# A change to a kernel

A Trainium2 kernel in raw Bass. Each change is traced through the code before it is run; then its result is given, and at the end why.

## The inputs

From the reference program:

~~~python
D_MODEL = 1024
BATCH = 1
SEQ = 256
DEPTH = 2
DEC_BATCH = 8
DEC_SEQ = 4
PAST_LEN = 2048
PAGE_SIZE = 128
CHUNK = 128
A_GROUPS = 8
A_GROUP_DIM = 128
D_A = A_GROUPS * A_GROUP_DIM
D_B = D_MODEL
CONV_W = 31
N_MEM = 256
M_HEADS = 4
M_HEAD_DIM = 256
D_M = M_HEADS * M_HEAD_DIM
PEER_HEADS = 8
PEER_KEY_DIM = 128
PEER_HALF = PEER_KEY_DIM // 2
N_KEYS = 128
N_EXPERTS = N_KEYS * N_KEYS
PEER_TOPK = 16
PEER_BLOCK = 256
EPS = 1e-6
SPLITS = [D_A, 2 * D_A, 2 * D_A + D_B, 2 * D_A + 2 * D_B, 2 * D_A + 2 * D_B + D_M,
          2 * D_A + 2 * D_B + D_M + D_MODEL, 2 * D_A + 2 * D_B + D_M + 2 * D_MODEL]
D_IN = 2 * D_A + 2 * D_B + D_M + 3 * D_MODEL
kernel_name = 'hybrid_sgu_conformer_peer_decoder_step'
_drawn_inputs = setup_inputs
def setup_inputs(seed: int = 0) -> dict:
    key = jax.random.key(seed)
    ks = iter(jax.random.split(key, 40))
    f32 = jnp.float32
    def nrm(shape, scale):
        return jax.random.normal(next(ks), shape, f32) * scale
    def gain(shape):
        return 1.0 + 0.05 * jax.random.normal(next(ks), shape, f32)
    return {
        'x_prompt': nrm((BATCH, SEQ, D_MODEL), 1.0),
        'x_sample': nrm((DEC_BATCH, DEC_SEQ, D_MODEL), 1.0),
        'mem_prompt': nrm((BATCH, N_MEM, D_MODEL), 1.0),
        'cache_mem_k': nrm((DEPTH, DEC_BATCH, N_MEM, M_HEADS, M_HEAD_DIM), 1.0),
        'cache_mem_v': nrm((DEPTH, DEC_BATCH, N_MEM, M_HEADS, M_HEAD_DIM), 1.0),
        'state_conv': nrm((DEPTH, DEC_BATCH, CONV_W - 1, D_B), 0.5),
        'norm_mix_g': gain((DEPTH, D_MODEL)),
        'w_in': nrm((DEPTH, D_MODEL, D_IN), D_MODEL ** -0.5),
        'a_ln_g': gain((DEPTH, D_A)),
        'a_ln_b': nrm((DEPTH, D_A), 0.02),
        'a_ws': nrm((DEPTH, A_GROUPS, CHUNK, CHUNK), 0.5 * CHUNK ** -0.5),
        'a_bs': gain((DEPTH, A_GROUPS, CHUNK)),
        'b_conv_w': nrm((DEPTH, CONV_W, D_B), CONV_W ** -0.5),
        'b_conv_b': nrm((DEPTH, D_B), 0.02),
        'b_ln_g': gain((DEPTH, D_B)),
        'b_ln_b': nrm((DEPTH, D_B), 0.02),
        'mem_norm_g': gain((DEPTH, D_MODEL)),
        'w_mem_k': nrm((DEPTH, D_MODEL, D_M), D_MODEL ** -0.5),
        'w_mem_v': nrm((DEPTH, D_MODEL, D_M), D_MODEL ** -0.5),
        'w_o_a': nrm((DEPTH, D_A, D_MODEL), D_A ** -0.5),
        'w_o_b': nrm((DEPTH, D_B, D_MODEL), D_B ** -0.5),
        'w_o_m': nrm((DEPTH, D_M, D_MODEL), D_M ** -0.5),
        'w_out': nrm((DEPTH, D_MODEL, D_MODEL), 0.5 * D_MODEL ** -0.5),
        'norm_ffn_g': gain((DEPTH, D_MODEL)),
        'peer_wq': nrm((DEPTH, D_MODEL, PEER_HEADS * PEER_KEY_DIM), D_MODEL ** -0.5),
        'peer_keys': nrm((DEPTH, PEER_HEADS, 2, N_KEYS, PEER_HALF), PEER_HALF ** -0.5),
        'peer_u': nrm((DEPTH, N_EXPERTS, D_MODEL), D_MODEL ** -0.5),
        'peer_v': nrm((DEPTH, N_EXPERTS, D_MODEL), (PEER_HEADS * PEER_TOPK) ** -0.5),
        'final_norm_g': gain((D_MODEL,)),
    }
def setup_inputs(seed=0):
    import zlib
    import numpy as np
    out = dict(_drawn_inputs(seed))
    spreads = {}
    factors = {'a_ln_b': 2.787,
     'a_bs': 4.172,
     'b_conv_b': 4.812,
     'b_ln_g': 3.731,
     'b_ln_b': 8.0,
     'norm_ffn_g': 3.812}
    for name, (base, spread) in spreads.items():
        noise = np.random.default_rng([zlib.crc32(name.encode()), seed]).standard_normal(out[name].shape)
        drawn = base * np.exp(spread * noise) if base else spread * noise
        out[name] = __import__('jax').numpy.asarray(drawn.astype(out[name].dtype))
    for name, factor in factors.items():
        out[name] = (out[name] * factor).astype(out[name].dtype)
    return out
~~~

## The kernel

This version passes the check below. Parts that the changes do not touch are left out, as marked.

~~~python
from contextlib import ExitStack
import numpy as np
import concourse.bass as bass
from concourse import mybir
F32 = mybir.dt.float32
U32 = mybir.dt.uint32
ALU = mybir.AluOpType
ACT = mybir.ActivationFunctionType
AX = mybir.AxisListType
P = 128
DEPTH = 2
D = 1024
KB = D // P
T_S = 32
NSEQ, DSEQ = 8, 4
TILES = 3
CONV_W = 31
PAST = CONV_W - 1
M = 256
HEADS, HD = 4, 256
EPS = 1e-6
PH, NK, TOPK = 8, 128, 16
NEXP = NK * NK
NEG = -3.0e38
PORTIONS = 2 * DEPTH
COLS = (P, P + T_S)
TB = ((0,), (1, 2))
GROUPS = (4, 5)
STEPS = (8, 10)
FIRST = [sum(STEPS[i % 2] for i in range(m)) for m in range(PORTIONS + 1)]
NSTEP = FIRST[PORTIONS]
PAIRS = 8
SLOTS = 5
SCORE_SLOTS = 10
GROUP = []
for _m in range(PORTIONS):
    _t = [(2, P, 0)] if _m % 2 else []
    _t += [(_m % 2, 32 * _j, 32 * _j) for _j in range(4)]
    GROUP += [(_m,) + _g for _g in _t]
def items(m):
    if m % 2 == 0:
        kinds = [("glu", 8), ("mk", 4), ("mv", 4), ("q", 4), ("va", 4), ("mg", 0, 8), ("ua", 4), ("mg", 8, 24),
                 ("out", 4), ("ffn", 1), ("wq", 4), ("keys", 1)]
    else:
        kinds = [("glu", 8), ("q", 4), ("ck", 8), ("va", 4), ("cv", 8), ("mg", 0, 8), ("ua", 4), ("mg", 8, 24),
                 ("out", 4), ("ffn", 1), ("wq", 4), ("keys", 1)]
    return [(m, k[0], i) for k in kinds for i in range(*k[1:])]
ITEMS = [it for m in range(PORTIONS) for it in items(m)]
ITEM = {it: n for n, it in enumerate(ITEMS)}
RING = 4
WKIND = [("glu", 8), ("mk", 4), ("mv", 4), ("q", 4), ("va", 4), ("ua", 4), ("mg", 24), ("out", 4), ("wq", 4)]
WROW = {}
for _k, _c in WKIND:
    for _i in range(_c):
        WROW[_k, _i] = len(WROW)
NW = len(WROW)
PER = dict(
# ... lines 58 to 70 left out
RUN = ("ids", "cmax", "gexp", "scaled", "dots", "gel", "diag", "v_used", "xrep", "xadd")
def at(name, m, k):
    return sum(PER[name][i % 2] for i in range(m)) + k
def freed(m, kind, i):
    nt = len(TB[m % 2])
    name, k = {"glu": ("pe_glu", 2 * i + 2), "mk": ("pe_mk", 2 * i + 2), "mv": ("pe_mv", 2 * i + 2), "q": ("pe_q", 2 * i + 2),
               "ck": ("pe_sk", i + 1), "va": ("pe_va", nt * (i + 1)), "cv": ("pe_so", i + 1), "mg": ("pe_mg", 2 * i + 2),
               "ua": ("pe_ua", 2 * i + 2), "out": ("pe_out", nt * (i + 1)), "ffn": ("xfrow", nt), "wq": ("pe_wq", 2 * i + 2),
               "keys": ("pe_sc", STEPS[m % 2])}[kind]
    return name, at(name, m, k)
def parts(p):
    h = (3.6, 4.4)[p]
    out = [("tr", 6)] + [(f"glu{c}", h) for c in range(8)]
    if p == 0:
        out += [(f"mk{i}", 6.9) for i in range(4)] + [(f"mv{i}", 6.9) for i in range(4)]
    out += [(f"q{i}", h) for i in range(4)] + [(f"at{i}", 4) for i in range(8)]
    if p:
        out += [(f"sk{n}", 2.5) for n in range(8)]
    out += [(f"va{i}", (3.5, 6.9)[p]) for i in range(4)]
    if p:
        out += [("pts", 3)] + [(f"sv{n}", 2.5) for n in range(8)] + [("ot", 3)]
    out += [(f"mg{i}", h) for i in range(8)] + [(f"ua{i}", h) for i in range(4)] + [(f"sg{i}", 2.5) for i in range(4)]
    out += [(f"mg{i}", h) for i in (8, 9)] + [("csum", 4)] + [(f"mg{i}", h) for i in (10, 11, 12)] + [("csq", 5)]
    out += [(f"mg{i}", h) for i in range(13, 24)] + [(f"out{i}", (3.5, 6.9)[p]) for i in range(4)]
    out += [("tr2", 12)] + [(f"wq{i}", h) for i in range(4)] + [(f"sc{k}", 1) for k in range(STEPS[p])]
    return out
PLACE = []
for _p in range(2):
    _at, _place = 0.0, {}
    for _name, _cost in parts(_p):
        _place[_name] = _at
        _at += _cost
    _place["end"] = _at
    PLACE.append(_place)
LEAD, TAIL = 2, 14
def reach(m, u):
    last = PAIRS * STEPS[(m - 1) % 2] - TAIL
    return PLACE[m % 2]["end"] * (u - LEAD) / (last - LEAD) if u < last else 1e9
def stepper(work):
    head = [next(work, None)]
    def upto(limit):
        while head[0] is not None and head[0] <= limit:
            head[0] = next(work, None)
    return upto
def build(nc, x_in, consts_in, mem_in, cache_in, state_in, w_in, small_in, rows_in, ffn_in, fing_in, ws_in, wss_in, bs_in,
          keys_in, uv_in, y_out, memk_out, memv_out, convp_out, convs_out, vn_out):
    with ExitStack() as ctx:
        def sb(name, shape, dt=F32):
            return ctx.enter_context(nc.sbuf_tensor(name, shape, dt))
        def sem(name):
            return ctx.enter_context(nc.semaphore(name))
        S = {name: sem("s_" + name) for name in tuple(PER) + RUN}
        w_landed = [sem(f"w_landed{i}") for i in range(RING)]
        uv_landed = [sem(f"uv_landed{i}") for i in range(SLOTS)]
        x_landed = [sem(f"x_landed{t}") for t in range(TILES)]
        consts_landed, small_landed, rows_landed = sem("consts_landed"), sem("small_landed"), sem("rows_landed")
        mem_landed, state_landed, ws_landed, kv_landed = sem("mem_landed"), sem("state_landed"), sem("ws_landed"), sem("kv_landed")
        fing_landed, y_rows = sem("fing_landed"), sem("y_rows")
        kv_stored, conv_stored, vn_stored, y_stored = sem("kv_stored"), sem("conv_stored"), sem("vn_stored"), sem("y_stored")
        sq_y, ms_y, rt_y = sem("sq_y"), sem("ms_y"), sem("rt_y")
        uv_region = sb("uv", [P, 2 * SLOTS * 2 * D])
        uvbuf = [uv_region[:, 2 * D * i:2 * D * (i + 1)] for i in range(2 * SLOTS)]
# ... lines 133 to 136 left out
        ident, ones = consts[:, 0:P], consts[:, P:2 * P]
# ... lines 138 to 143 left out
        def feature(name):
            return sb(name, [P, KB, COLS[1]])
        xnT, yMA, yB, merged = feature("xnT"), feature("yMA"), feature("yB"), feature("merged")
        merged_flat = merged[:, :, :].rearrange("p c t -> p (c t)")
        prob = [merged_flat[:, M * i:M * (i + 1)] for i in range(2)]
        probT = [merged_flat[:, M * (2 + i):M * (3 + i)] for i in range(2)]
# ... lines 150 to 182 left out
        def cut(n):
            taken[0] += n
            return pick[:, taken[0] - n:taken[0]]
# ... lines 186 to 201 left out
        ab_u = idx_u[:, 80:112]
        bank = [ctx.enter_context(nc.psum_tensor(f"bank{i}", [P, 512], F32)) for i in range(8)]
        vbank, B = bank[0:2], bank[2:8]
        block = ctx.enter_context(nc.Block())
        ROWS = (P, T_S)
        def landed(m, kind, i):
            n = ITEM[m, kind, i]
            return w_landed[n % RING], 16 * (n // RING + 1)
        def buf(m, kind, i):
            return ring[ITEM[m, kind, i] % RING]
        @block.sync
        def _(sp):
            def load(m, kind, i):
                n = ITEM[m, kind, i]
                l = m // 2
                if n >= RING:
                    name, k = freed(*ITEMS[n - RING])
                    sp.wait_ge(S[name], k)
                to = ring[n % RING]
                if kind == "ffn":
                    sp.dma_start(to[:, 0:D], ffn_in[P * l:P * (l + 1), :]).then_inc(w_landed[n % RING], 16)
                elif kind == "keys":
                    sp.dma_start(to, keys_in[P * l:P * (l + 1), :]).then_inc(w_landed[n % RING], 16)
                elif kind in ("ck", "cv"):
                    r = 2 * NSEQ * l + (NSEQ if kind == "cv" else 0) + i
                    sp.dma_start(to, cache_in[P * r:P * (r + 1), :]).then_inc(w_landed[n % RING], 16)
                else:
                    r = NW * l + WROW[kind, i]
                    sp.dma_start(to, w_in[P * r:P * (r + 1), :]).then_inc(w_landed[n % RING], 16)
            sp.dma_start(x[:, 0], x_in[:, 0]).then_inc(x_landed[0], 16)
            sp.dma_start(consts[:, :], consts_in).then_inc(consts_landed, 16)
            for m in range(PORTIONS):
# ... lines 234 to 241 left out
                for n, it in enumerate(items(m)):
# ... lines 243 to 246 left out
                        if m == 0:
                            sp.dma_start(x[:, 1], x_in[:, 1]).then_inc(x_landed[1], 16)
                            sp.dma_start(x[0:T_S, 2], x_in[0:T_S, 2]).then_inc(x_landed[2], 16)
                    if p == 1 and n == 0:
                        sp.wait_ge(S["pe_mv"], at("pe_mv", m, 0))
                        sp.dma_start(ext_s_flat, state_in[rows_l, :]).then_inc(state_landed, 16)
                    if p == 1 and n == 4:
                        sp.wait_ge(S["pe_xt"], at("pe_xt", m, 3))
                        sp.wait_ge(kv_stored, 32 * (l + 1))
                        sp.dma_start(phase[:, 0:2 * D], memk_out[rows_l, :]).then_inc(kv_landed, 16)
                        sp.dma_start(phase[:, 2 * D:4 * D], memv_out[rows_l, :]).then_inc(kv_landed, 16)
                    load(*it)
                    kind, i = it[1:]
                    if p == 1 and (kind, i) == ("q", 3):
                        sp.wait_ge(S["glu"], at("glu", m, 8))
                        sp.dma_start(convp_out[rows_l, :].rearrange("p (c t) -> p c t", c=KB),
                                     ext_p[:, :, P:P + PAST]).then_inc(conv_stored, 16)
                        sp.dma_start(convs_out[rows_l, :], ext_s_flat).then_inc(conv_stored, 16)
                    if p == 0 and (kind, i) == ("va", 0):
                        sp.wait_ge(S["kt"], at("kt", m, 8))
# ... lines 267 to 269 left out
                    if (kind, i) == (("va", 3), ("ck", 3))[p]:
                        sp.wait_ge(S["pe_o"], at("pe_o", m, 4))
                        sp.wait_ge(kv_stored, 32 * (l + 1))
                        sp.dma_start(phase[:, 2 * D:4 * D], rows_in[rows_l, :]).then_inc(rows_landed, 16)
                    if (kind, i) == ("mg", 5):
                        sp.wait_ge(S["ln_done"], at("ln_done", m, 1 + p))
                        sp.dma_start(wsT, ws_in[rows_l, :].rearrange("p (g t) -> p g t", g=KB)).then_inc(ws_landed, 16)
                        if p:
                            sp.dma_start(wsS, wss_in[T_S * l:T_S * (l + 1), :].rearrange("p (g t) -> p g t", g=KB)).then_inc(ws_landed, 16)
                            sp.dma_start(vn_out[T_S * l:T_S * (l + 1), :], vn[1]).then_inc(vn_stored, 16)
            sp.wait_ge(S["pe_sc"], at("pe_sc", PORTIONS, 0))
            sp.dma_start(fing, fing_in).then_inc(fing_landed, 16)
            sp.wait_ge(y_rows, 1)
# ... lines 283 to 292 left out
        def _(pool):
            def gather(t):
                s, k, b = t // PAIRS, t % PAIRS, t % SLOTS
                pool.wait_ge(S["ids"], s + 1)
                if t >= SLOTS:
                    pool.wait_ge(S["v_used"], t - SLOTS + 1)
                for i in range(2):
                    c = 16 * (s % 2) + 2 * k + i
                    nc.gpsimd.indirect_dma_start(
                        out=uvbuf[2 * b + i], out_offset=None, in_=uv_in,
                        in_offset=bass.IndirectOffsetOnAxis(ap=ids[:, c:c + 1], axis=0),
                    ).then_inc(uv_landed[b], 16)
            def mixing(m):
                l, p = m // 2, m % 2
                place = PLACE[p]
                yield place["tr"]
                if m:
                    pool.wait_ge(S["conv"], at("conv", m, 0))
                if p == 0:
                    if m:
                        pool.wait_ge(conv_stored, 32 * l)
                    nc.gpsimd.memset(ext_p[:, :, 0:PAST], 0.0).then_inc(S["head"], 1)
                else:
                    pool.wait_ge(S["glu"], at("glu", m, 0))
                    nc.gpsimd.tensor_copy(ext_p[:, :, 0:PAST], ext_p[:, :, P:P + PAST]).then_inc(S["head"], 1)
                if p:
                    yield place["at3"]
                    pool.wait_ge(S["conv_s"], at("conv_s", m, 1))
                    pool.wait_ge(conv_stored, 32 * (l + 1))
                    nc.gpsimd.memset(ext_s_flat[:, 0:256 * NSEQ], 0.0).then_inc(S["seq_zero"], 1)
                    pool.wait_ge(S["seq_zero"], at("seq_zero", m, 1))
                    pool.wait_ge(S["q"], at("q", m, 8))
                    nc.gpsimd.tensor_copy(seqz_own, yMA[:, :, P:P + T_S].rearrange("p b (n t) -> p n b t", n=NSEQ)).then_inc(S["qz"], 1)
                    yield place["pts"]
                    pool.wait_ge(S["pe_sk"], at("pe_sk", m, NSEQ))
                    pool.wait_ge(S["pt_s"], at("pt_s", m, 1))
                    nc.gpsimd.tensor_copy(seqz_own, probT[0].rearrange("p (b n t) -> p n b t", b=8, n=NSEQ)).then_inc(S["pz"], 1)
                yield place["mg0"]
                pool.wait_ge(rows_landed, 16 * (m + 1))
                for t in range(1 + p):
                    r = ROWS[t]
                    pool.wait_ge(S["ln_norm"], at("ln_norm", m, t + 1))
                    nc.gpsimd.tensor_tensor(vn[t], vn[t], a_ln_g[0:r], ALU.mult).then_inc(S["ln_g"], 1)
                    pool.wait_ge(S["ln_g"], at("ln_g", m, t + 1))
                    nc.gpsimd.tensor_tensor(vn[t], vn[t], a_ln_b[0:r], ALU.add).then_inc(S["ln_done"], 1)
                yield place["mg7"]
                pool.wait_ge(ws_landed, 48 * l + (48 if p else 16))
                nc.gpsimd.affine_select(out=wsT, in_=wsT, compare_op=ALU.is_ge, fill=0.0, base=0,
                                        pattern=[[0, KB], [1, P]], channel_multiplier=-1).then_inc(S["ws_masked"], 1)
                if p:
                    nc.gpsimd.affine_select(out=wsS, in_=wsS, compare_op=ALU.is_ge, fill=0.0, base=0,
                                            pattern=[[0, KB], [1, T_S]], channel_multiplier=-1).then_inc(S["ws_masked"], 1)
            stepper(mixing(0))(1e9)
            for t in range(SLOTS):
                gather(t)
            for m in range(PORTIONS):
                mix = stepper(mixing(m + 1)) if m + 1 < PORTIONS else None
                for u in range(PAIRS * STEPS[m % 2]):
                    t = PAIRS * FIRST[m] + u
                    if t + SLOTS < PAIRS * NSTEP:
                        gather(t + SLOTS)
                    if mix:
                        mix(reach(m + 1, u - 1))
        @block.scalar
        def _(act):
            def A(out, in_, func, name, bias=0.0, scale=1.0, accum=None):
                ins = nc.scalar.activation(out, in_, func, bias=bias, scale=scale, **({} if accum is None else {"accum_out": accum}))
                return ins.then_inc(S[name], 1)
            def mixing(m):
                l, p = m // 2, m % 2
# ... lines 363 to 405 left out
                def weigh(h):
                    act.wait_ge(S["nm"], at("nm", m, h + 1))
                    if h >= 2:
                        act.wait_ge(S["pe_pt"], at("pe_pt", m, h - 1))
                    A(prob[h % 2], B[2 + h % 2][:, 0:M], ACT.Exp, "pexp", bias=nmax[:, h % 2:h % 2 + 1], scale=HD ** -0.5,
                      accum=rsum[:, h % 2:h % 2 + 1])
                def turned(h):
                    act.wait_ge(S["pe_pt"], at("pe_pt", m, h + 1))
                    if h >= 2:
                        act.wait_ge(S["pe_o"], at("pe_o", m, h - 1))
                    A(probT[h % 2], B[0][:, 0:M], ACT.Copy, "pt")
                def mixed(h):
                    act.wait_ge(S["pe_o"], at("pe_o", m, h + 1))
                    A(yMA[:, 2 * h:2 * h + 2, 0:P], B[4 + h % 2][:, 0:256].rearrange("p (c t) -> p c t", c=2), ACT.Copy, "o")
                yield place["at0"]
# ... lines 421 to 444 left out
                for i in range(4):
# ... lines 446 to 450 left out
                    if p:
                        act.wait_ge(S["pe_va"], at("pe_va", m, 2 * i + 2))
                        for g in range(4):
                            ins = nc.scalar.activation(vn[1][:, 256 * i + 64 * g:256 * i + 64 * (g + 1)],
                                                       B[4 + i % 2][32 * g:32 * (g + 1), 0:64], ACT.Gelu)
                        ins.then_inc(S["va"], 1)
                act.wait_ge(S["lnv"], at("lnv", m, 1))
                for t in range(1 + p):
                    r = ROWS[t]
                    A(lrt[0:r, t:t + 1], lnv[0:r, t:t + 1], ACT.Sqrt, "rt_ln")
                if p:
                    yield place["pts"]
                    act.wait_ge(S["pe_pts"], at("pe_pts", m, 1))
                    act.wait_ge(S["pe_o"], at("pe_o", m, 3))
                    A(probT[0], B[0][:, 0:M], ACT.Copy, "pt_s")
                    yield place["sv7"]
                    act.wait_ge(S["pe_so"], at("pe_so", m, NSEQ))
                    A(osel, B[1][:, 0:256], ACT.Copy, "osel")
                    yield place["ot"]
                    act.wait_ge(S["pe_ot"], at("pe_ot", m, 1))
                    A(yMA[:, :, P:P + T_S].rearrange("p (h d) t -> p h d t", h=HEADS),
                      B[0][:, 0:256].rearrange("p (d h t) -> p h d t", d=2, h=HEADS), ACT.Copy, "o_s")
                def gates(first, last):
                    for c in range(first, last):
                        yield place[f"mg{c}"]
                        act.wait_ge(S["pe_mg"], at("pe_mg", m, 2 * c + 1))
                        if c >= 2:
                            act.wait_ge(S["mg"], at("mg", m, c - 1))
                        A(sg[:, c % 2, 0:nt], B[c % 2][:, 0:nt], ACT.Tanh, "gsig", scale=0.5)
                yield from gates(0, 8)
# ... lines 481 to 528 left out
            def repeat_rows(gg, i):
                m, t, _, r0 = GROUP[gg]
                if i == 0:
                    act.wait_ge(S["xfrow"], at("xfrow", m + 1, 0))
                    if gg >= 2:
                        act.wait_ge(S["dots"], 2 * PAIRS * (gg - 1))
                ins = nc.scalar.activation(xrep[gg % 2][32 * i:32 * (i + 1), :], xnf[1 if t == 2 else 0][r0:r0 + 32], ACT.Copy)
                if i == 3:
                    ins.then_inc(S["xrep"], 1)
            def gate_exp(s):
                act.wait_ge(S["cmax"], s + 1)
                A(gexp, cand_v, ACT.Exp, "gexp", bias=ncmax, accum=gsum)
            def diags(t):
                s, k = t // PAIRS, t % PAIRS
                act.wait_ge(S["gel"], t + 1)
                act.wait_ge(S["scaled"], 2 * s + k // 4 + 1)
                if t >= 4:
                    act.wait_ge(S["v_used"], t - 3)
                for i in range(2):
                    c = 2 * k + i
                    ins = nc.scalar.activation(diag[:, t % 4, i], gated_fold[:, c], ACT.Copy, scale=gel[:, 16 * (s % 2) + c:16 * (s % 2) + c + 1])
                ins.then_inc(S["diag"], 1)
            def final(t, j):
                r = T_S if t == 2 else P
                act.wait_ge(S["pe_sc"], at("pe_sc", PORTIONS, 0))
                act.wait_ge(S["xadd"], (sum(GROUPS[i % 2] for i in range(PORTIONS - 1)), sum(GROUPS[i % 2] for i in range(PORTIONS - 1)) + 1,
                                        len(GROUP))[j])
                nc.scalar.activation(y_rows_buf[t], x[0:r, t], ACT.Square, accum_out=ssq[0:r, t:t + 1]).then_inc(sq_y, 1)
                act.wait_ge(ms_y, j + 1)
                nc.scalar.activation(rt[0:r, t:t + 1], msq[0:r, t:t + 1], ACT.Sqrt).then_inc(rt_y, 1)
            act.wait_ge(consts_landed, 16)
            stepper(mixing(0))(1e9)
            for i in range(4):
                repeat_rows(0, i)
            gate_exp(0)
            for m in range(PORTIONS):
                mix = stepper(mixing(m + 1)) if m + 1 < PORTIONS else None
                for u in range(PAIRS * STEPS[m % 2]):
                    t = PAIRS * FIRST[m] + u
                    s, k = t // PAIRS, t % PAIRS
                    act.wait_ge(S["dots"], t + 1)
                    c = 16 * (s % 2) + 2 * k
                    A(gel[:, c:c + 2], hid[:, c:c + 2], ACT.Gelu, "gel")
                    diags(t)
# ... lines 573 to 584 left out
        def _(dve):
            V = nc.vector
            def mixing(m):
                l, p = m // 2, m % 2
                place, nt, tiles = PLACE[p], COLS[p], TB[p]
                def convolve(c0, taps):
                    for w in taps:
                        dve.drain()
                        for c in range(c0, c0 + 4):
                            if w == 0:
                                V.tensor_scalar(yB[:, c, 0:P], ext_p[:, c, 0:P], wconv[:, c, 0:1], conv_b[:, c:c + 1], ALU.mult, ALU.add)
                            else:
                                ins = V.scalar_tensor_tensor(out=yB[:, c, 0:P], in0=ext_p[:, c, w:w + P], scalar=wconv[:, c, w:w + 1],
                                                             in1=yB[:, c, 0:P], op0=ALU.mult, op1=ALU.add)
                            if w == CONV_W - 1 and c == KB - 1:
                                ins.then_inc(S["conv"], 1)
# ... lines 601 to 614 left out
                def conv(n):
                    for _ in range(n):
                        if done[0] < 2 * CONV_W:
                            convolve(4 * (done[0] // CONV_W), (done[0] % CONV_W,))
                            done[0] += 1
# ... lines 620 to 625 left out
                for i, t in enumerate(tiles):
# ... lines 627 to 629 left out
                    dve.drain()
                    V.tensor_scalar(xr[i], x[0:r, t], rstd[0:r, t:t + 1], None, ALU.mult).then_inc(S["xrow"], 1)
                for i in range(2):
                    dve.wait_ge(S["pe_xt"], at("pe_xt", m, i + 1))
# ... lines 634 to 679 left out
                def att_max(h):
                    j = h % 2
                    dve.wait_ge(S["pe_s"], at("pe_s", m, h + 1))
                    V.tensor_reduce(rmax[:, j:j + 1], B[2 + j][:, 0:M], AX.X, ALU.max)
                    dve.drain()
                    V.tensor_scalar(nmax[:, j:j + 1], rmax[:, j:j + 1], -HD ** -0.5, None, ALU.mult).then_inc(S["nm"], 1)
                def att_norm(h):
                    j = h % 2
                    dve.wait_ge(S["pexp"], at("pexp", m, h + 1))
                    V.reciprocal(rinv[:, j:j + 1], rsum[:, j:j + 1])
                    dve.drain()
                    V.tensor_scalar(prob[j], prob[j], rinv[:, j:j + 1], None, ALU.mult).then_inc(S["p"], 1)
                def beside(i):
                    if p == 0:
                        conv(2)
                    elif i < 2:
                        sample_taps(range(20 + 6 * i, min(CONV_W, 26 + 6 * i)))
                    else:
                        conv(2)
# ... lines 699 to 729 left out
                    V.tensor_scalar(prob[0], prob[0], rinv[:, 0:1], None, ALU.mult).then_inc(S["p_s"], 1)
# ... lines 731 to 767 left out
                            V.tensor_tensor(out, out, gate_c, ALU.add).then_inc(S["mg"], 1)
# ... lines 769 to 820 left out
            def top16(vals, idx, src, scratch):
                V.max(vals[:, 0:8], src)
                dve.drain()
                V.max_index(idx[:, 0:8], vals[:, 0:8], src)
                V.match_replace(scratch, vals[:, 0:8], src, NEG)
                dve.drain()
                V.max(vals[:, 8:16], scratch)
                dve.drain()
                V.max_index(idx[:, 8:16], vals[:, 8:16], scratch)
            def pick_half(s, half):
                if half == 0:
                    m = next(i for i in range(PORTIONS) if s < FIRST[i + 1])
                    dve.wait_ge(S["score"], at("score", m, s - FIRST[m] + 1))
                    dve.drain()
                top16(top_v[:, 16 * half:16 * half + 16], top_i[:, 16 * half:16 * half + 16],
                      scores[:, s % SCORE_SLOTS, NK * half:NK * (half + 1)], rest[:, NK * half:NK * (half + 1)])
            def pick_pairs():
                dve.drain()
                V.tensor_tensor(cand.rearrange("p (a b) -> p a b", a=16), top_v[:, 0:16].unsqueeze(2).to_broadcast([P, 16, 16]),
                                top_v[:, 16:32].unsqueeze(1).to_broadcast([P, 16, 16]), ALU.add)
                V.tensor_copy(top_if, top_i)
                dve.drain()
                top16(cand_v, cand_i, cand, rest)
                dve.drain()
                V.tensor_scalar(ncmax, cand_v[:, 0:1], -1.0, None, ALU.mult).then_inc(S["cmax"], 1)
            def pick_experts(s, l):
                V.tensor_scalar(ab_u[:, 0:16], cand_i, 4, None, ALU.logical_shift_right)
# ... lines 848 to 862 left out
                dve.drain()
                V.tensor_scalar(ids[:, 16 * (s % 2):16 * (s % 2) + 16], eid_f, float(NEXP * l), None, ALU.add).then_inc(S["ids"], 1)
            def gates(s):
                dve.wait_ge(S["gexp"], s + 1)
                V.reciprocal(grec, gsum)
                dve.drain()
                V.tensor_scalar(gate[:, 16 * (s % 2):16 * (s % 2) + 16], gexp, grec, None, ALU.mult)
                dve.drain()
            def dots(t):
                s, k, b = t // PAIRS, t % PAIRS, t % SLOTS
                gg = s // 2
                if k == 0 and s % 2 == 0:
                    dve.wait_ge(S["xrep"], gg + 1)
                dve.wait_ge(uv_landed[b], 32 * (t // SLOTS + 1))
                for i in range(2):
                    c = 16 * (s % 2) + 2 * k + i
                    u = uvbuf[2 * b + i][:, 0:D]
                    ins = V.tensor_tensor_reduce(out=u, in0=u, in1=xrep[gg % 2][:, :], scale=1.0, scalar=0.0,
                                                 op0=ALU.mult, op1=ALU.add, accum_out=hid[:, c:c + 1])
                ins.then_inc(S["dots"], 1)
            def scale_fold(s, half):
                c = 16 * (s % 2) + 8 * half
                if s:
                    dve.wait_ge(S["diag"], PAIRS * (s - 1) + 4 * half + 4)
                V.tensor_tensor(gated_fold[:, 8 * half:8 * half + 8], fold.unsqueeze(1).to_broadcast([P, 8, 32]),
                                gate[:, c:c + 8].unsqueeze(2).to_broadcast([P, 8, 32]), ALU.mult).then_inc(S["scaled"], 1)
            def add_group(gg):
                m, t, _, r0 = GROUP[gg]
                dve.wait_ge(S["v_used"], 2 * PAIRS * (gg + 1))
                for i in range(2):
                    if i:
                        dve.drain()
                    for n in range(2):
                        xs = x[r0:r0 + 32, t, 512 * n:512 * (n + 1)]
                        ins = V.tensor_tensor(xs, xs, vbank[gg % 2][32 * (2 * i + n):32 * (2 * i + n + 1), :], ALU.add)
                ins.then_inc(S["xadd"], 1)
            def final(t, j):
                r = T_S if t == 2 else P
                dve.wait_ge(sq_y, j + 1)
                V.tensor_scalar(msq[0:r, t:t + 1], ssq[0:r, t:t + 1], 1.0 / D, EPS, ALU.mult, ALU.add).then_inc(ms_y, 1)
                dve.wait_ge(rt_y, j + 1)
                V.reciprocal(rstd[0:r, t:t + 1], rt[0:r, t:t + 1])
                dve.drain()
                dve.wait_ge(fing_landed, 16)
                V.scalar_tensor_tensor(out=y_rows_buf[t], in0=x[0:r, t], scalar=rstd[0:r, t:t + 1], in1=fing[0:r],
                                       op0=ALU.mult, op1=ALU.mult).then_inc(y_rows, 1)
            def layer(s):
                return next(i for i in range(PORTIONS) if s < FIRST[i + 1]) // 2
# ... lines 911 to 916 left out
            gates(0)
            scale_fold(0, 0)
            scale_fold(0, 1)
            pick_half(1, 0)
            for m in range(PORTIONS):
                mix = stepper(mixing(m + 1)) if m + 1 < PORTIONS else None
                for u in range(PAIRS * STEPS[m % 2]):
                    t = PAIRS * FIRST[m] + u
                    s, k = t // PAIRS, t % PAIRS
                    dots(t)
                    if k == 0 and s + 1 < NSTEP:
                        pick_half(s + 1, 1)
                    elif k == 1 and s + 1 < NSTEP:
# ... lines 930 to 953 left out
        def _(pe):
            MM = nc.tensor.matmul
            def weights(m, kind, i):
                pe.wait_ge(*landed(m, kind, i))
                return buf(m, kind, i).rearrange("p (k c) -> p k c", k=KB)
            def down(out, w, b, rhs):
                for k in range(KB):
                    ins = MM(out, w[:, k, P * b:P * (b + 1)], rhs(k), start=k == 0, stop=k == KB - 1)
                return ins
            def across(out, lhs, w):
                for k in range(KB):
                    ins = MM(out, lhs(k), w[:, k, :], start=k == 0, stop=k == KB - 1)
                return ins
            def across_sample(out, lhs, w):
                for k in range(KB):
                    for g in range(4):
                        ins = MM(out[32 * g:32 * (g + 1), 0:64], lhs(k), w[:, k, 64 * g:64 * (g + 1)], start=k == 0, stop=k == KB - 1)
                return ins
            def transposes(rows, rows_s, name, m, ready):
                p = m % 2
                pe.wait_ge(S[ready], at(ready, m, 1))
                for i in range(2):
                    for k in range(4):
                        ins = nc.tensor.transpose(B[i][:, P * k:P * (k + 1)], rows[:, P * (4 * i + k):P * (4 * i + k + 1)], ident)
                    ins.then_inc(S[name], 1)
                if p:
                    pe.wait_ge(S[ready], at(ready, m, 2))
                    for k in range(KB):
                        ins = nc.tensor.transpose(B[2][:, T_S * k:T_S * (k + 1)], rows_s[:, P * k:P * (k + 1)], ident[0:T_S, 0:T_S])
                    ins.then_inc(S[name], 1)
            def mixing(m):
                l, p = m // 2, m % 2
                place, nt, tiles = PLACE[p], COLS[p], TB[p]
                def tokens(k):
                    return xnT[:, k, 0:nt]
# ... lines 989 to 1037 left out
                def att_scores(h):
                    if h == 0:
                        pe.wait_ge(S["q"], at("q", m, 8))
                        pe.wait_ge(S["glu"], at("glu", m, 8))
                        if p:
                            pe.wait_ge(kv_landed, 32 * (l + 1))
                    if h >= 2:
                        pe.wait_ge(S["pexp"], at("pexp", m, h - 1))
                    for d in range(2):
                        ins = MM(B[2 + h % 2][:, 0:M], yMA[:, 2 * h + d, 0:P], kT[:, 2 * h + d], start=d == 0, stop=d == 1)
                    ins.then_inc(S["pe_s"], 1)
                def att_turn(h):
                    pe.wait_ge(S["p"], at("p", m, h + 1))
                    if h:
                        pe.wait_ge(S["pt"], at("pt", m, h))
                    elif p:
                        pe.wait_ge(S["sig"], at("sig", m, 8))
                    else:
                        pe.wait_ge(S["vm"], at("vm", m, 8))
                    for i in range(2):
                        ins = nc.tensor.transpose(B[0][:, P * i:P * (i + 1)], prob[h % 2][:, P * i:P * (i + 1)], ident)
                    ins.then_inc(S["pe_pt"], 1)
                def att_out(h):
                    pe.wait_ge(S["pt"], at("pt", m, h + 1))
                    if h >= 2:
                        pe.wait_ge(S["o"], at("o", m, h - 1))
                    for d in range(2):
                        for i in range(2):
                            a = HD * h + P * d
                            ins = MM(B[4 + h % 2][:, P * d:P * (d + 1)], vmem[:, i, a:a + P], probT[h % 2][:, P * i:P * (i + 1)],
                                     start=i == 0, stop=i == 1)
                    ins.then_inc(S["pe_o"], 1)
                yield place["at0"]
                att_scores(0)
# ... lines 1072 to 1099 left out
                for i in range(4):
# ... lines 1101 to 1104 left out
                        pe.wait_ge(S["o"], at("o", m, 4))
                    if i >= 2:
                        pe.wait_ge(S["va"], at("va", m, (1 + p) * (i - 1)))
                    across(B[2 + i % 2][:, 0:256], lambda k: xnT[:, k, 0:P], w).then_inc(S["pe_va"], 1)
                    if p:
                        across_sample(B[4 + i % 2], lambda k: xnT[:, k, P:nt], w).then_inc(S["pe_va"], 1)
                if p:
                    yield place["pts"]
                    pe.wait_ge(S["p_s"], at("p_s", m, 1))
                    pe.wait_ge(S["pt"], at("pt", m, 4))
                    for i in range(2):
                        ins = nc.tensor.transpose(B[0][:, P * i:P * (i + 1)], prob[0][:, P * i:P * (i + 1)], ident)
                    ins.then_inc(S["pe_pts"], 1)
                    for n in range(NSEQ):
                        yield place[f"sv{n}"]
                        pe.wait_ge(S["pz"], at("pz", m, 1))
                        pe.wait_ge(*landed(m, "cv", n))
                        vc = buf(m, "cv", n).rearrange("p (i d) -> p i d", i=2)
                        for i in range(2):
# ... lines 1124 to 1128 left out
                    pe.wait_ge(S["osel"], at("osel", m, 1))
                    pe.wait_ge(S["pt_s"], at("pt_s", m, 1))
                    for d in range(2):
                        ins = nc.tensor.transpose(B[0][:, P * d:P * (d + 1)], osel[:, P * d:P * (d + 1)], ident)
                    ins.then_inc(S["pe_ot"], 1)
                def gated(first, last, branch):
                    for c in range(first, last):
                        yield place[f"mg{c}"]
                        w = weights(m, "mg", c)
                        if c == 0:
                            pe.wait_ge(S["pt"], at("pt", m, 4))
                            pe.wait_ge(S["o"], at("o", m, 4))
                            if p:
# ... lines 1142 to 1145 left out
                        if c == 0:
                            pe.wait_ge(S["va"], at("va", m, 4 * (1 + p)))
                        if c == 8:
                            pe.wait_ge(S["ya"], at("ya", m, 8))
                        if c == 16:
                            pe.wait_ge(S["yb"], at("yb", m, 8))
                        if c >= 2:
                            pe.wait_ge(S["mg"], at("mg", m, c - 1))
                        down(B[2 + c % 2][:, 0:nt], w, 1, lambda k: branch[:, k, 0:nt]).then_inc(S["pe_mg"], 1)
                yield from gated(0, 8, yMA)
# ... lines 1156 to 1194 left out
                for i in range(4):
                    yield place[f"out{i}"]
                    w = weights(m, "out", i)
                    if i == 0:
                        pe.wait_ge(S["mg"], at("mg", m, 24))
                    if i >= 2:
                        pe.wait_ge(S["xo"], at("xo", m, (1 + p) * (i - 1)))
# ... lines 1202 to 1229 left out
            def values(t):
                s, k, b = t // PAIRS, t % PAIRS, t % SLOTS
                gg = s // 2
                first, last = s % 2 == 0 and k == 0, s % 2 == 1 and k == PAIRS - 1
                if first and gg >= 2:
                    pe.wait_ge(S["xadd"], gg - 1)
                pe.wait_ge(S["diag"], t + 1)
                pe.wait_ge(uv_landed[b], 32 * (t // SLOTS + 1))
                for i in range(2):
                    for n in range(2):
                        c = 32 * (2 * i + n)
                        ins = MM(vbank[gg % 2][c:c + 32, :], diag[:, t % 4, i], uvbuf[2 * b + i][:, D + 512 * n:D + 512 * (n + 1)],
                                 start=first, stop=last)
                ins.then_inc(S["v_used"], 1)
            pe.wait_ge(consts_landed, 16)
            stepper(mixing(0))(1e9)
            for m in range(PORTIONS):
                mix = stepper(mixing(m + 1)) if m + 1 < PORTIONS else None
                for u in range(PAIRS * STEPS[m % 2]):
                    values(PAIRS * FIRST[m] + u)
                    if mix:
                        mix(reach(m + 1, u))
def kernel(**inputs):
    import concourse.bacc as bacc
    from concourse.bass_utils import run_bass_kernel_spmd
    I = {k: np.asarray(v) for k, v in inputs.items()}
    L = DEPTH
    def cols(w):
        return w.reshape(KB, P, -1).transpose(1, 0, 2)
    xs = I["x_sample"].reshape(T_S, D)
    x_rows = np.stack([I["x_prompt"][0, :P], I["x_prompt"][0, P:], np.concatenate([xs] * 4)], axis=1)
    consts = np.concatenate([np.eye(P), np.ones((P, P)), np.tile(np.eye(32), (4, 1)), np.tile(np.arange(16), (P, 1))], axis=1).astype(np.float32)
    memT = cols(np.ascontiguousarray(I["mem_prompt"][0].T)).reshape(P, -1)
    ck = I["cache_mem_k"].reshape(L, NSEQ, M, HEADS, 2, P).transpose(0, 1, 5, 3, 4, 2).reshape(L, NSEQ, P, -1)
# ... lines 1264 to 1271 left out
        def blocks(a, b):
            return [np.concatenate([a[:, :, P * c:P * (c + 1)], b[:, :, P * c:P * (c + 1)]], axis=2) for c in range(KB)]
        def quarters(a):
            return [a[:, :, 256 * i:256 * (i + 1)] for i in range(4)]
# ... lines 1276 to 1282 left out
    def chan(a):
        return a.reshape(L, KB, P).transpose(0, 2, 1)
# ... lines 1285 to 1311 left out
    args = {k: nc.dram_tensor(k, a.shape, mybir.dt.from_np(a.dtype), kind="ExternalInput").ap() for k, a in arrays.items()}
    args.update({k: nc.dram_tensor(k, s, F32, kind="ExternalOutput").ap() for k, s in outs.items()})
# ... lines 1314 to 1325 left out
~~~

## The check

Each version is built for the chip and then run in the instruction-level simulator with its race detector on. The run must end, and the outputs must be finite and agree with the reference within bounds. A version can fail by a data race, a semaphore race, a deadlock, NaN or inf, wrong values, a read of memory that it has not written, or a refusal by the build. The simulator fills memory that was never written with NaN and refuses most reads of bytes that still belong to an earlier tile.

## Change 1, to the kernel above

~~~diff
--- before.py
+++ after.py
@@ -45,7 +45,8 @@
         kinds = [("glu", 8), ("q", 4), ("ck", 8), ("va", 4), ("cv", 8), ("mg", 0, 8), ("ua", 4), ("mg", 8, 24),
                  ("out", 4), ("ffn", 1), ("wq", 4), ("keys", 1)]
     return [(m, k[0], i) for k in kinds for i in range(*k[1:])]
-ITEMS = [it for m in range(PORTIONS) for it in items(m)]
+EARLY = items(1)[:2 * SLOTS]
+ITEMS = [it for m in range(PORTIONS) for it in items(m) if it not in EARLY]
 ITEM = {it: n for n, it in enumerate(ITEMS)}
 RING = 4
 WKIND = [("glu", 8), ("mk", 4), ("mv", 4), ("q", 4), ("va", 4), ("ua", 4), ("mg", 24), ("out", 4), ("wq", 4)]
@@ -103,8 +104,14 @@
     _place["end"] = _at
     PLACE.append(_place)
 LEAD, TAIL = 2, 14
+EARLY_SLOT = 2
 def reach(m, u):
     last = PAIRS * STEPS[(m - 1) % 2] - TAIL
+    if m == 1 and u <= EARLY_SLOT:
+        return PLACE[1][("glu2", "glu4", "glu6", "q0", "q2")[u + 2]] - 0.1
+    if m == 1 and u < last:
+        first = PLACE[1]["q2"]
+        return first + (PLACE[1]["end"] - first) * (u - EARLY_SLOT) / (last - EARLY_SLOT)
     return PLACE[m % 2]["end"] * (u - LEAD) / (last - LEAD) if u < last else 1e9
 def stepper(work):
     head = [next(work, None)]
@@ -122,6 +129,7 @@
         S = {name: sem("s_" + name) for name in tuple(PER) + RUN}
         w_landed = [sem(f"w_landed{i}") for i in range(RING)]
         uv_landed = [sem(f"uv_landed{i}") for i in range(SLOTS)]
+        early_landed = [sem(f"early_landed{i}") for i in range(len(EARLY))]
         x_landed = [sem(f"x_landed{t}") for t in range(TILES)]
         consts_landed, small_landed, rows_landed = sem("consts_landed"), sem("small_landed"), sem("rows_landed")
         mem_landed, state_landed, ws_landed, kv_landed = sem("mem_landed"), sem("state_landed"), sem("ws_landed"), sem("kv_landed")
@@ -205,9 +213,13 @@
         block = ctx.enter_context(nc.Block())
         ROWS = (P, T_S)
         def landed(m, kind, i):
+            if (m, kind, i) in EARLY:
+                return early_landed[EARLY.index((m, kind, i))], 16
             n = ITEM[m, kind, i]
             return w_landed[n % RING], 16 * (n // RING + 1)
         def buf(m, kind, i):
+            if (m, kind, i) in EARLY:
+                return uvbuf[EARLY.index((m, kind, i))]
             return ring[ITEM[m, kind, i] % RING]
         @block.sync
         def _(sp):
@@ -250,14 +262,19 @@
                     if p == 1 and n == 0:
                         sp.wait_ge(S["pe_mv"], at("pe_mv", m, 0))
                         sp.dma_start(ext_s_flat, state_in[rows_l, :]).then_inc(state_landed, 16)
-                    if p == 1 and n == 4:
+                    if n == (0, 11, 0, 4)[m] and p == 1:
                         sp.wait_ge(S["pe_xt"], at("pe_xt", m, 3))
                         sp.wait_ge(kv_stored, 32 * (l + 1))
                         sp.dma_start(phase[:, 0:2 * D], memk_out[rows_l, :]).then_inc(kv_landed, 16)
                         sp.dma_start(phase[:, 2 * D:4 * D], memv_out[rows_l, :]).then_inc(kv_landed, 16)
-                    load(*it)
+                    if it not in EARLY:
+                        load(*it)
                     kind, i = it[1:]
-                    if p == 1 and (kind, i) == ("q", 3):
+                    if m == 0 and kind == "mg" and i < len(EARLY):
+                        early = EARLY[i]
+                        r = WROW[early[1:]]
+                        sp.dma_start(uvbuf[i], w_in[P * r:P * (r + 1), :]).then_inc(early_landed[i], 16)
+                    if p == 1 and (kind, i) == (None, ("ck", 1), None, ("q", 3))[m]:
                         sp.wait_ge(S["glu"], at("glu", m, 8))
                         sp.dma_start(convp_out[rows_l, :].rearrange("p (c t) -> p c t", c=KB),
                                      ext_p[:, :, P:P + PAST]).then_inc(conv_stored, 16)
@@ -296,6 +313,9 @@
                 pool.wait_ge(S["ids"], s + 1)
                 if t >= SLOTS:
                     pool.wait_ge(S["v_used"], t - SLOTS + 1)
+                else:
+                    name, c = freed(*EARLY[2 * t + 1])
+                    pool.wait_ge(S[name], c)
                 for i in range(2):
                     c = 16 * (s % 2) + 2 * k + i
                     nc.gpsimd.indirect_dma_start(
@@ -343,10 +363,12 @@
                     nc.gpsimd.affine_select(out=wsS, in_=wsS, compare_op=ALU.is_ge, fill=0.0, base=0,
                                             pattern=[[0, KB], [1, T_S]], channel_multiplier=-1).then_inc(S["ws_masked"], 1)
             stepper(mixing(0))(1e9)
+            early = stepper(mixing(1))
+            early(reach(1, -1))
             for t in range(SLOTS):
                 gather(t)
             for m in range(PORTIONS):
-                mix = stepper(mixing(m + 1)) if m + 1 < PORTIONS else None
+                mix = early if m == 0 else stepper(mixing(m + 1)) if m + 1 < PORTIONS else None
                 for u in range(PAIRS * STEPS[m % 2]):
                     t = PAIRS * FIRST[m] + u
                     if t + SLOTS < PAIRS * NSTEP:
@@ -563,6 +585,8 @@
             gate_exp(0)
             for m in range(PORTIONS):
                 mix = stepper(mixing(m + 1)) if m + 1 < PORTIONS else None
+                if m == 0:
+                    mix(reach(1, -2))
                 for u in range(PAIRS * STEPS[m % 2]):
                     t = PAIRS * FIRST[m] + u
                     s, k = t // PAIRS, t % PAIRS
@@ -920,6 +944,8 @@
             pick_half(1, 0)
             for m in range(PORTIONS):
                 mix = stepper(mixing(m + 1)) if m + 1 < PORTIONS else None
+                if m == 0:
+                    mix(reach(1, -2))
                 for u in range(PAIRS * STEPS[m % 2]):
                     t = PAIRS * FIRST[m] + u
                     s, k = t // PAIRS, t % PAIRS
@@ -1245,6 +1271,8 @@
             stepper(mixing(0))(1e9)
             for m in range(PORTIONS):
                 mix = stepper(mixing(m + 1)) if m + 1 < PORTIONS else None
+                if m == 0:
+                    mix(reach(1, -1))
                 for u in range(PAIRS * STEPS[m % 2]):
                     values(PAIRS * FIRST[m] + u)
                     if mix:
~~~

### Trace

1. The hunks, in order.
- `EARLY = items(1)[:2 * SLOTS]`: ten items leave `ITEMS`, so `ITEM` indices and ring slots change from portion 1 on.
- `reach`: new limits for m == 1, with a table indexed by `u + 2` for u from -2 to 2, and a line above that.
- Ten new semaphores, `early_landed`.
- `landed` and `buf` send early items to `early_landed[i]` and `uvbuf[i]`.
- SP: the memk/memv reload into `phase` moves to n == 11 in portion 1; early items skip `load`; ten early loads follow mg0..mg9 of portion 0; the conv store moves to after ck1.
- Pool: gathers 0..4 wait on `freed(*EARLY[2 * t + 1])`, and `mixing(1)` starts before the gathers.
- ACT and DVE run `mix(reach(1, -2))` before their loops; PE runs `mix(reach(1, -1))`.

2. Contents and shapes. `items(1)` opens with glu0..7, q0, q1, so EARLY[0..7] are glu and EARLY[8], EARLY[9] are q. `uvbuf` has 2 * 5 = 10 pieces of 2 * D = 2048 fp32 columns. `weights` views 8 x 256 = 2048 columns, which fits. Portion 1 has l = 0, so row `WROW[early[1:]]` without `NW * l` is correct, and the keys ("glu", c) and ("q", i) exist. It is a plain DMA into SBUF, with no cast.

3. Ring renumbering. Portion 0 has 8+4+4+4+4+8+4+16+4+1+4+1 = 62 items, and q2 of portion 1 becomes n = 62, slot 2. `load` waits `freed(*ITEMS[58])`, and 58 is wq1 (59 wq2, 60 wq3, 61 keys). The landed count is 16 * (62 // 4 + 1) = 256, against 240 for item 58. q3 pairs with wq2, ck0 with wq3, ck1 with keys, ck2 with q2. Slot and count both come from `ITEM`, so they agree through the last item.

4. Does an early load overwrite something live in `uv_region`? In the printed code only gathers, `dots` and `values` use it, all later. Lines 133 to 136 and 150 to 182 are out and could alias it. mg0's load waits `freed` of va0, `pe_va` 1, so the mk, mv, q and attention matmuls are behind it on PE. Nothing printed conflicts.

5. Does a gather overwrite weights still being read? Gather t writes `uvbuf[2t]` and `uvbuf[2t + 1]`. t = 0 waits `pe_glu` at (1, 4), both halves of glu0 and glu1. t = 2 waits for glu5, count 12. t = 4 waits `pe_q` at (1, 4), q0 and q1. The increments sit on matmuls, and the Trainium skill's TensorE page says matmuls complete in program order, so the even item is covered too. The gather does not wait on `early_landed`, but `weights` waits it at 16 before those matmuls, which orders the load first. Each `early_landed[i]` has a single DMA, and `uv_landed` still counts only gathers. From t = 5, `v_used` protects as before.

6. Is there a cycle between the gathers and portion 1? The ACT and DVE reach calls inside their loops are left out; the -2 start suggests u - 1, and the orders are tried with that.
- Before the loops: ACT and DVE finish glu0 and glu1 evacuation; PE runs glu0..3. Pool has issued the head copy, since `early(reach(1, -1))` precedes the gathers.
- Gather 0 needs glu1: met. `dots(0)`, gel, diag, `values(0)` proceed. Gather 1 needs glu3: met, at the latest after `dots(0)` and the next evacuations.
- PE after `values(0)`: glu4, glu5; this frees gather 2. After `values(1)`: glu6, glu7; this frees gather 3. After `values(2)`: q0, q1; this frees gather 4.
- `values(2)` needs gather 2 only, `values(3)` gather 3, `values(4)` gather 4. Each comes after the matmuls it depends on.

7. The tightest place is q1. If its bank needs q0 evacuated, that work lies under `reach(1, 2)`, thus in trip u = 3 on ACT, after `diags(3)`. `diags(3)` needs `dots(3)`, which needs gather 3, not gather 4. Pool issues gather 3 before it blocks on gather 4. So q0 drains, q1 runs, gather 4 goes, and `dots(4)` follows. In a middle trip, u = 20, gather 25 waits `v_used` 21; PE reaches it with data gathered long before. For u at or above 50, the limit is 1e9, as before. The table index runs 0..4 under this assumption and is monotone into the line.

8. Do the PE transposes of portion 1 hit banks still read by ACT from the last scores of portion 0? PE now goes straight from `mixing(0)` to them, without `values` between. `transposes` waits `xrow`. DVE issues that `xrow` after `gates(0)`, which waits `gexp`; ACT issues `gate_exp(0)` after `stepper(mixing(0))(1e9)`. ScalarE is strict FIFO in the skill, so the score copies lie before `gexp`. The suspicion closes on `dve.wait_ge(S["gexp"], s + 1)`.

9. Could portion 1 change what PEER of portion 0 needs? Portion 1 reads x tiles 1 and 2, while `add_group` for portion 0 writes tile 0. New xnT data needs `pe_xt`, which stands behind all wq and score matmuls on PE. `xnf` was already read by later `repeat_rows` beside `mixing(1)` in the earlier code, at u = 2 and on. DVE scratch between `pick_half(1, 0)` and `pick_half(1, 1)` is `rest`, `top_v` and `top_i`; the visible mixing lines do not name them. The aliases are left out.

10. The moved SP work. The reload at n == 11 keeps `pe_xt` at (1, 3) and `kv_stored` 32; PE passes that in its pre-loop call. q2 is loaded first, and q3 follows without needing attention. `att_scores(0)` still waits `kv_landed` 32. The conv store waits `glu` at (1, 8) after ck1; glu needs neither ck2 nor the cache. Pool still waits `conv_stored` 32 before its memset of `ext_s_flat`, and at portion 2 before the `ext_p` memset. The rows load at ck3 comes after, still behind `pe_o`. Portion 3 takes ("q", 3) and 4 as before.

11. The early Pool head copy writes `ext_p[:, :, 0:PAST]` from columns P on. It waits `conv` at (1, 0), all of portion 0's convolution. Its next block, at at3, is beyond the glu4 limit, so Pool does not wait for q before gather 0.

12. Semaphores grow by ten. The skill gives 256 per core; `PER` is partly out, but the named ones suggest room. No SBUF is added.

13. Weighing: no fault appears in the printed lines. The riskiest new access is gather t writing over weights in `uvbuf`, closed by `pool.wait_ge(S[name], c)` with `freed(*EARLY[2 * t + 1])`. The remaining risk is a hidden alias of `uv_region` or of scratch exposed by the earlier start, or a cycle through the unseen reach calls. The forecast is a pass.

Verdict before the run: it passes the check (chance of passing: 80 in 100).

### Result

The version deadlocked.

~~~text
DeadlockException: Deadlock detected!
simulate(): machine quiescent with 9 timeline(s) still parked — deadlock:
  Core 0: PL waits for PE, PE waits for PL.
  Core 0: PL is stuck at I-839 (RegisterMove, just before kernel.py:321): s_v_used (Sem186) is 17 and must be >= 18. PE I-13782 (Matmult, kernel.py:1267) would add 1, but comes 22 instructions after I-13758, where PE is stuck; 270 more instructions would add to it.
  Core 0: PE is stuck at I-13758 (EventSemaphore, just before kernel.py:1151): s_pz (Sem138) is 0 and must be >= 1. PL I-846 (TensorCopy, kernel.py:349) would add 1, but comes 5 instructions after I-839, where PL is stuck; 1 more instruction would add to it.
  Core 0: SP is stuck at I-247 (DMACopy, kernel.py:239): s_pe_so (Sem139) is 0 and must be >= 1. PE I-13766 (Matmult, kernel.py:1151) would add 1, but comes 8 instructions after I-13758, where PE is stuck; 15 more instructions would add to it.
  Core 0: DVE is stuck at I-7553 (EventSemaphore, just before kernel.py:787): s_pe_mg (Sem164) is 48 and must be >= 50. PE I-13870 (Matmult, kernel.py:987) would add 1, but comes 99 instructions after I-13758, where PE is stuck; 143 more instructions would add to it.
  Core 0: ACT is stuck at I-3550 (Activation, kernel.py:381): s_pe_so (Sem139) is 0 and must be >= 8. PE I-13766 (Matmult, kernel.py:1151) would add 1, but
~~~

## Trying a fix

PL waits for s_v_used 18 in gather(22), trip u = 17. PE has done values(0) to values(16) and, in `mix(reach(1, 16))`, waits for pz at sv0. Pool's last limit was `reach(1, 15)`. The change's new line in `reach` gives 50 + 323.8 * (u - 2) / 48: 137.7 at 15 and 144.4 at 16. Pool's pts is 138.4 and PE's sv0 141.4, so PE crosses both in one trip while Pool's copy lies behind the blocked gather. The old line separated them: 140.2 at 20, 147.9 at 21. Pool must enter this block at least one trip before sv0. Starting it at va3, 131.5, leaves 9.9, above either line's step of 6.75 or 7.79. The other printed Pool places, at3 and mg7, lie 20 and 22 before sk0 and sg0.

~~~diff
--- before.py
+++ after.py
@@ -344,5 +344,5 @@
                     pool.wait_ge(S["q"], at("q", m, 8))
                     nc.gpsimd.tensor_copy(seqz_own, yMA[:, :, P:P + T_S].rearrange("p b (n t) -> p n b t", n=NSEQ)).then_inc(S["qz"], 1)
-                    yield place["pts"]
+                    yield place["va3"]
                     pool.wait_ge(S["pe_sk"], at("pe_sk", m, NSEQ))
                     pool.wait_ge(S["pt_s"], at("pt_s", m, 1))
~~~

Pool enters the block in trip 16, after gather(21), and waits for `pt_s` while PE's trip 16 supplies `pe_pts`. ACT and DVE need likely only trip 17, whose gather is already out. In portion 3 Pool enters in its trip 20, after the gather five trips ahead, so the same margin holds. Data waits and semaphore counts stay unchanged. The remaining risk is a later left-out wait or alias exposed by the earlier schedule; a pass is more likely than not. Chance of passing: 77 in 100.

The patched version passed the check.

The run confirms that entering Pool's block at va3 cures the hang; the patched version was not run on a chip. Pool may now wait for `pt_s` sooner, which can hold back its next gather. "The other printed Pool places, at3 and mg7" leaves out tr and mg0, and "147.9 at 21" is 148.0. That sk0 consumes at3's work and sg0 mg7's, and the limits of ACT and DVE, are guesses at left-out lines. "Pool must enter this block at least one trip before sv0" is too strict when trips are counted: the patched Pool enters in its trip 16, and PE reaches sv0 in its own trip 16.

## Why change 1 failed

The rule comes from the code. Pool calls `mix(reach(m + 1, u - 1))` after its gather, and PE calls `mix(reach(m + 1, u))` after `values`, so Pool's limit lags PE's by one trip. Pool cannot make this up in its next trip, whose gather waits through `v_used` for the `values` that PE issues only after the mix in which it is stuck. The place of a producer on Pool must lie within the limit of the trip before the one in which PE reaches the wait. A gap of at least one trip's advance guarantees that; before the change only the alignment of the line protected the smaller gap. The in-order instruction streams would hang on a chip too (not run).

The trace in hindsight. Step 7 went wrong at its middle trip: "gather 25 waits `v_used` 21; PE reaches it with data gathered long before." It checked only gathered data and assumed that PE could always reach the next `values`. It never placed the mixing blocks on the new line. Step 6 looked for a cycle only through glu and q, and step 11 stopped at at3. No step visited `pe.wait_ge(S["pz"], at("pz", m, 1))`. Step 13 was therefore false in saying that no fault appears in the printed lines, and it left the risk of a cycle to the unseen reach calls: the `pz` wait, its producer and the reach calls of Pool and PE are all printed.

Summing `parts(1)` gives a gap of only 3 between pts and sv0, while a trip advances about 6.75. That is the place to evaluate both limits. Portion 3 keeps the old line, so the narrow gap there was still protected by alignment, though the failing run never reached it; the patched version widens it for both portions. The ring recount in step 3 and the early-gather order in step 5 hold, but they do not bear on this cycle.

To carry over. When a change alters the pacing of interleaved streams whose limits differ by a trip, and the lagging engine's next trip waits for the leading one's, evaluate both limits at each trip where a cross-engine wait first becomes reachable. Check that its producer's place is already within the lagging engine's limit, or that the gap between the two places is at least one trip's advance.
